# A change to a kernel

A Trainium2 kernel in Tile. Each change is traced through the code before it is run; then its result is given, and at the end why.

## The reference

~~~python
import numpy as np
def setup_inputs():
    batch, seq, dim = 32, 512, 1024
    return {
        "x": np.random.randn(batch, seq, dim).astype(np.float32),
    }
def reference(x: np.ndarray) -> np.ndarray:
    return np.sum(x, axis=-1).astype(np.float32)
import numpy as _np_drawn
_drawn = setup_inputs
def setup_inputs():
    _np_drawn.random.seed(54002051)
    return _drawn()
~~~

## The kernel

This version passes the check below.

~~~python
import concourse.bass as bass
import concourse.tile as tile
from concourse import bass_utils, mybir
F32 = mybir.dt.float32
ADD = mybir.AluOpType.add
COPY = mybir.ActivationFunctionType.Copy
X = mybir.AxisListType.X
BLOCKS = (113, 15)
G = 16
BUFS = 3
ACT_ROWS = 7
CUT = 576
CUTS = (0, 9, 13, 15)
EARLY = 2
def row_sums(nc, x: bass.AP, out: bass.AP):
    P = nc.NUM_PARTITIONS
    x_flat = x.flatten_outer_dims()
    R, D = x_flat.shape
    C = R // P
    assert R % P == 0 and C == sum(BLOCKS)
    out_flat = out.rearrange("a (b c) -> (a b c)", c=1)
    xs, outs = [], []
    r0 = 0
    for n in BLOCKS:
        xs.append(x_flat[r0 : r0 + P * n].rearrange("(p c) d -> p (c d)", p=P))
        outs.append(out_flat[r0 : r0 + P * n].rearrange("(p c) -> p c", p=P))
        r0 += P * n
    def sbuf(name, n):
        return nc.alloc_sbuf_tensor(name, [P, n], F32)
    xt = [sbuf(f"xt{i}", G * D) for i in range(BUFS)]
    lead = sbuf("lead", D)
    tail = sbuf("tail", D + 16)
    pairs = [sbuf(f"pairs{i}", D // 2) for i in range(3)]
    sums = [sbuf(f"res{i}", n) for i, n in enumerate(BLOCKS)]
    x_z, res_z = xs[0], sums[0]
    Z = BLOCKS[0]
    z0 = Z - G
    names = [f"slot{i}" for i in range(BUFS)] + ["first", "piece0", "piece1", "piece2", "tail0"]
    names += ["tail1", "vec", "act", "early_store", "store"]
    sems = {n: nc.alloc_semaphore(n) for n in names}
    slots = [sems[f"slot{i}"] for i in range(BUFS)]
    vec, act = sems["vec"], sems["act"]
    numbers = [s.num for s in sems.values()]
    assert numbers == list(range(numbers[0], numbers[0] + len(numbers)))
    count = {"vec": 0, "act": 0}
    def rows_dve(t, j, n, res, c):
        nc.vector.tensor_reduce(
            out=res[:, c : c + n],
            in_=t[:, j * D : (j + n) * D].rearrange("p (j d) -> p j d", d=D),
            axis=X,
            op=ADD,
        ).then_inc(vec, 1)
        count["vec"] += 1
    def rows_act(t, j, n, res, c):
        for i in range(n):
            v = t[:, (j + i) * D : (j + i + 1) * D]
            nc.scalar.activation(
                out=v, in_=v, func=COPY, accum_out=res[:, c + i : c + i + 1]
            ).then_inc(act, 1)
            count["act"] += 1
    def pairs_dve(t, a, b, acc, pairs):
        h = (a + b) // 2
        nc.vector.tensor_tensor_reduce(
            out=pairs[:, 0 : h - a], in0=t[:, a:h], in1=t[:, h:b], scale=1.0, scalar=0.0,
            op0=ADD, op1=ADD, accum_out=acc,
        ).then_inc(vec, 1)
        count["vec"] += 1
    groups = []
    for k, n in enumerate(BLOCKS):
        c = 1 if k == 0 else 0
        end = z0 if k == 0 else n
        while c < end:
            m = min(G, end - c)
            groups.append((k, c, m))
            c += m
    n_bufs = len(groups)
    freed = {}
    loads = [(0, lead[:, :], xs[0][:, 0:D], sems["first"])]
    for b, (k, c, m) in enumerate(groups):
        loads.append((b, xt[b % BUFS][:, 0 : m * D], xs[k][:, c * D : (c + m) * D], slots[b % BUFS]))
    last = xt[n_bufs % BUFS]
    for k, (i, j) in enumerate(zip(CUTS, CUTS[1:])):
        loads.append((n_bufs, last[:, i * D : j * D], x_z[:, (z0 + i) * D : (z0 + j) * D], sems[f"piece{k}"]))
    for k, (i, j, gap) in enumerate(((0, CUT, 0), (CUT, D, 16))):
        e = (Z - 1) * D
        loads.append((0, tail[:, i + gap : j + gap], x_z[:, e + i : e + j], sems[f"tail{k}"]))
    nc.vector.memset(tail[:, CUT + 15 : CUT + 16], 0.0).then_inc(vec, 1)
    count["vec"] += 1
    nc.vector.wait_ge(sems["first"], 16)
    rows_dve(lead, 0, 1, sums[0], 0)
    for b, (k, c, m) in enumerate(groups):
        a = ACT_ROWS if b == n_bufs - 1 else 0
        nc.vector.wait_ge(slots[b % BUFS], 16 * (b // BUFS + 1))
        rows_dve(xt[b % BUFS], 0, m - a, sums[k], c)
        freed[b] = count["vec"]
        if a:
            nc.scalar.wait_ge(slots[b % BUFS], 16 * (b // BUFS + 1))
            rows_act(xt[b % BUFS], m - a, a, sums[k], c + m - a)
    body_vec, body_act = count["vec"], count["act"]
    for k in range(2):
        i, j = CUTS[k], CUTS[k + 1]
        h = (j - i) // 2
        nc.vector.wait_ge(sems[f"piece{k}"], 16)
        rows_dve(last, i, h, res_z, z0 + i)
        nc.scalar.wait_ge(sems[f"piece{k}"], 16)
        rows_act(last, i + h, j - i - h, res_z, z0 + i + h)
    nc.scalar.wait_ge(sems["piece2"], 16)
    rows_act(last, 14, 1, res_z, z0 + 14)
    nc.vector.wait_ge(sems["piece2"], 16)
    pairs_dve(last, 13 * D, 14 * D, res_z[:, z0 + 13 : z0 + 14], pairs[2])
    nc.vector.wait_ge(sems["tail0"], 16)
    pairs_dve(tail, 0, CUT, tail[:, CUT + 14 : CUT + 15], pairs[0])
    nc.vector.wait_ge(vec, count["vec"])
    nc.vector.engine_nop()
    nc.vector.wait_ge(sems["tail1"], 16)
    pairs_dve(tail, CUT + 14, D + 16, res_z[:, Z - 1 : Z], pairs[1])
    for b, dst, src, s in loads:
        if b >= BUFS:
            nc.sync.wait_ge(vec, freed[b - BUFS])
        nc.sync.dma_start(out=dst, in_=src).then_inc(s, 16)
    nc.sync.wait_ge(sems["piece2"], 16)
    nc.sync.wait_ge(vec, body_vec)
    nc.sync.wait_ge(act, body_act)
    for k, n in enumerate(BLOCKS):
        end = z0 if k == 0 else n
        nc.sync.dma_start(out=outs[k][:, 0:end], in_=sums[k][:, 0:end]).then_inc(sems["early_store"], 16)
    nc.sync.wait_ge(vec, count["vec"])
    nc.sync.wait_ge(act, count["act"])
    nc.sync.dma_start(out=outs[0][:, z0:Z], in_=res_z[:, z0:Z]).then_inc(sems["store"], 16)
    nc.sync.wait_ge(sems["early_store"], 16 * len(BLOCKS))
    nc.sync.sem_clear(range(numbers[0], sems["store"].num))
    nc.sync.wait_ge(sems["store"], 16).then_inc(sems["store"], -16)
def kernel_body(tc: tile.TileContext, x: bass.AP, out: bass.AP):
    tc.close()
    tc.compile()
    nc = tc.nc
    row_sums(nc, x, out)
    sp = mybir.EngineType.SP
    fn = nc.m.functions[0]
    entry, body = None, None
    for blk in fn.blocks:
        ops = [i for i in blk.instructions if i.engine == sp]
        if entry is None:
            entry = blk
        elif any(i.opcode == "DMACopy" for i in ops):
            body = blk
            break
    code = list(body.instructions)
    loads = [i for i in code if i.engine == sp and i.opcode == "DMACopy"][:EARLY]
    for load in loads:
        assert not load.sync_info.on_wait
        code.remove(load)
    body.instructions = code
    code = list(entry.instructions)
    at = next(k for k, i in enumerate(code) if i.engine == sp and i.opcode == "Drain")
    code[at:at] = loads
    entry.instructions = code
_INS = ['x']
_OUTS = [((32, 512), 'float32')]
def kernel(**inputs):
    import numpy as _np
    import concourse.bacc as _bacc
    import concourse.tile as _tile
    from concourse import mybir as _mybir
    from concourse.bass_utils import run_bass_kernel_spmd as _run
    nc = _bacc.Bacc("TRN2", target_bir_lowering=False, num_devices=1)
    arrays, args = {}, []
    for name in _INS:
        a = _np.ascontiguousarray(inputs[name])
        if a.dtype.kind in "iu":
            a = a.astype(_np.int64)
        arrays[f"in_{name}_dram"] = a
        args.append(nc.dram_tensor(f"in_{name}_dram", a.shape, _mybir.dt.from_np(a.dtype), kind="ExternalInput").ap())
    for i, (shape, dtype) in enumerate(_OUTS):
        dt = _mybir.dt.from_np(_np.dtype(dtype))
        args.append(nc.dram_tensor(f"out_{i}_dram", shape, dt, kind="ExternalOutput").ap())
    with _tile.TileContext(nc) as tc:
        kernel_body(tc, *args)
    r = _run(nc, [arrays], core_ids=[0])
    got = tuple(r.results[0][f"out_{i}_dram"] for i in range(len(_OUTS)))
    return got[0]
~~~

## The check

Each version is built for the chip and then run in the instruction-level simulator with its race detector on. The run must end, and the outputs must be finite and agree with the reference within bounds. A version can fail by a data race, a semaphore race, a deadlock, NaN or inf, wrong values, a read of memory that it has not written, or a refusal by the build. The simulator fills memory that was never written with NaN and refuses most reads of bytes that still belong to an earlier tile. Tile gives a tile its slot at its first write; tiles of one tag take their slots in the order in which the code first writes them, while other ready work may be reordered; a deadlock over slots is found when the kernel is built.

## Change 1, to the kernel above

~~~diff
--- before.py
+++ after.py
@@ -12,6 +12,7 @@
 CUT = 576
 CUTS = (0, 9, 13, 15)
 EARLY = 2
+HALF = 64
 def row_sums(nc, x: bass.AP, out: bass.AP):
     P = nc.NUM_PARTITIONS
     x_flat = x.flatten_outer_dims()
@@ -124,12 +125,15 @@
     for k, n in enumerate(BLOCKS):
         end = z0 if k == 0 else n
         nc.sync.dma_start(out=outs[k][:, 0:end], in_=sums[k][:, 0:end]).then_inc(sems["early_store"], 16)
+    nc.sync.wait_ge(act, count["act"])
     nc.sync.wait_ge(vec, count["vec"])
-    nc.sync.wait_ge(act, count["act"])
-    nc.sync.dma_start(out=outs[0][:, z0:Z], in_=res_z[:, z0:Z]).then_inc(sems["store"], 16)
+    nc.sync.dma_start(out=outs[0][0:HALF, z0:Z], in_=res_z[0:HALF, z0:Z]).then_inc(sems["store"], 16)
+    nc.scalar.wait_ge(act, count["act"])
+    nc.scalar.wait_ge(vec, count["vec"])
+    nc.scalar.dma_start(out=outs[0][HALF:P, z0:Z], in_=res_z[HALF:P, z0:Z]).then_inc(sems["store"], 16)
     nc.sync.wait_ge(sems["early_store"], 16 * len(BLOCKS))
     nc.sync.sem_clear(range(numbers[0], sems["store"].num))
-    nc.sync.wait_ge(sems["store"], 16).then_inc(sems["store"], -16)
+    nc.sync.wait_ge(sems["store"], 32).then_inc(sems["store"], -32)
 def kernel_body(tc: tile.TileContext, x: bass.AP, out: bass.AP):
     tc.close()
     tc.compile()
~~~

### Trace

1. Hunks in diff order.
 - Hunk 1 adds the constant `HALF = 64`.
 - Hunk 2a swaps SP's two final waits, so `act` now precedes `vec`.
 - Hunk 2b narrows SP's final store to partitions 0..63 of `res_z[:, z0:Z]`, incrementing `store` by 16.
 - Hunk 2c adds to the scalar queue a wait on `act`, a wait on `vec`, and a store of partitions 64..127 that also increments `store` by 16.
 - Hunk 2d changes the last SP wait to 32 and its decrement to -32.

2. Constants by hand. `BLOCKS = (113, 15)`, so Z = 113 and z0 = 97. Block 0 covers columns 1..96 in six groups of 16. Block 1 gives one group of 15, so `n_bufs` = 7 and `last = xt[1]`.
 - `vec`: memset 1, lead 2, seven groups 9 (`body_vec` = 9), two pieces 11, three `pairs_dve` 14.
 - `act`: 7 rows in the last group (`body_act` = 7), piece0 has 9 - 4 = 5, giving 12; piece1 has 2, giving 14; piece2 has 1, giving 15.
 - The final waits are therefore `act` >= 15 and `vec` >= 14 on both queues.

3. Does the swap in hunk 2a lose anything? Both counters only rise until the clear, and SP still passes both waits before its store. The order of two such waits is immaterial.

4. Do the two stores cover the result? `outs[0]` has shape [128, 113]; rows 0:64 and 64:128 at columns 97:113 are disjoint and complete. Source and destination are both fp32 [64, 16], so no cast is asked. The Trainium skill's DMA Bandwidth & Descriptors page lists SP and ACT as the HWDGE issuers, so a plain store from `nc.scalar` is legal. SBUF allocation does not change.

5. Does the scalar store read finished sums? Columns 97..112 of `res_z` are written by DVE reductions and ACT accumulators. Each of these increments `vec` or `act`, and `nc.scalar.wait_ge(act, count["act"])` with `nc.scalar.wait_ge(vec, count["vec"])` stand ahead of the DMA. The waits on 15 and 14 require every increment, so no write is left out and the data is ordered.

6. Can `store` be met early? Its only increments are 16 from each of the two stores, a total of 32. `wait_ge(sems["store"], 32)` needs both in full, and the -32 returns it to zero. Sharing the semaphore does no harm, because no wait uses an intermediate value. `EARLY` hoisting picks only SP instructions from the front of the body, so the new ACT DMA is not moved.

7. What does the clear touch? `nc.sync.sem_clear(range(numbers[0], sems["store"].num))` covers every semaphore below `store`, and `vec` and `act` are among them. In the unchanged part, each other wait on a cleared semaphore is settled before SP reaches the clear. The ACT wait on `piece2`, for example, precedes the activation that brings `act` to 15. DVE's waits on `tail1` and on `vec` precede the `pairs_dve` that brings `vec` to 14. SP waits for 15 and 14, so those waits have passed.

8. Are the two new scalar waits settled before that clear as well? SP's sequence is: wait `act` >= 15, wait `vec` >= 14, issue the lower store, wait `early_store` >= 32, clear. The early stores were issued by SP itself and need nothing from the new scalar lines. The scalar waits come after the last activation that raises `act`, and they raise nothing that SP awaits before clearing. The only evidence that ACT passed them is its store's increment of `store`, and `wait_ge(sems["store"], 32)` stands after the clear.

9. Following that to its effect: the last `pairs_dve` takes `vec` to 14, releasing SP and ACT independently. The engines run unsynchronized except through semaphores. If `early_store` is already at 32, SP can clear soon after its store is issued. An ACT still ahead of its `vec` wait would then see 0, and its store would never issue. `store` would stop at 16 and SP would wait for 32 without end. With the likelier timing ACT passes first and the numbers come out right, yet the clear remains unordered with both scalar waits.

10. Weighing: coverage, operand legality, store count and data ordering all close. The fault is that `sem_clear` over `vec` and `act` has no ordering against the new scalar waits on those two semaphores. The lack of ordering is present on every schedule, while the hang it could cause needs an unlucky one. The forecast is that the race detector reports a semaphore race between SP's clear and the waits on the scalar queue.

Verdict before the run: it fails with a semaphore race (chance of passing: 6 in 100).

### Result

The version failed with a semaphore race.

~~~text
SemaphoreRace: SP (I-163) clears semaphore 109:vec from 14 to 0 and is not ordered after Activation (I-161)'s wait for it >= 14, which this update can make false again: on hardware the wait may pass before that, after it, or never.
~~~

## Trying a fix

Step 8 found this fault. The message's SP (I-163) is the `sem_clear` that takes `vec` from 14 to 0, and Activation (I-161) is `nc.scalar.wait_ge(vec, count["vec"])`. The new scalar wait on `act` is equally exposed; putting the wait for `store` >= 32 before the clear orders both.

~~~diff
--- before.py
+++ after.py
@@ -133,6 +133,6 @@
     nc.scalar.dma_start(out=outs[0][HALF:P, z0:Z], in_=res_z[HALF:P, z0:Z]).then_inc(sems["store"], 16)
     nc.sync.wait_ge(sems["early_store"], 16 * len(BLOCKS))
+    nc.sync.wait_ge(sems["store"], 32).then_inc(sems["store"], -32)
     nc.sync.sem_clear(range(numbers[0], sems["store"].num))
-    nc.sync.wait_ge(sems["store"], 32).then_inc(sems["store"], -32)
 def kernel_body(tc: tile.TileContext, x: bass.AP, out: bass.AP):
     tc.close()
~~~

The count of 32 needs the full 16 from the scalar store, which ACT issues only after its waits on `act` and `vec`. SP then clears, so neither wait can still be pending. Nothing the stores need comes from the clear, so no cycle arises, and -32 still brings `store` to zero outside the cleared range. The remaining risk is a second race hidden behind the first, which the counts make unlikely. Chance of passing: 94 in 100.

The patched version passed the check.

The pass confirms that the check finds no race, hang or wrong value once the clear follows the 32-wait; the patched version was not run on a chip. The patch cures the fault for both scalar waits and keeps the split store. It gives up the overlap of the clear with the two final stores' completion. Another place to mend: keep the clear early for the other semaphores, and clear only `vec` and `act` after the 32-wait.

## Why change 1 failed

The rule comes from the message: a clear must be ordered after every wait it can make false again. In the original kernel the early clear was safe because ACT had no wait on `vec` or `act`, DVE's last `vec` wait precedes an increment that SP awaits, and the other waits on the two are SP's own. The skill states that engines run independently except through semaphores, so a chip is exposed to the hang of step 9 (not run).

The trace in hindsight. Step 8 decided it: it placed the 32-wait on `store` after the clear and found no other sign from ACT. Recounting gives seven groups, `vec` 14 and `act` 15, as step 2 says. The result settles the ordering doubt for `vec`; the same doubt for the scalar wait on `act`, raised in steps 8 and 10, is not named by the message but follows from the same code.

To carry over. When a change adds a wait on a semaphore that another engine clears, as a store moved to another engine does here, check that the clear is ordered after that wait, for example by a signal that follows the wait and that the clearing engine awaits before the clear.
